# A change to a kernel

A Trainium2 kernel in Tile. Each change is traced through the code before it is run; then its result is given, and at the end why.

## The inputs

From the reference program:

~~~python
D_MODEL = 1024
BATCH = 1
SEQ = 256
DEPTH = 2
GRID_W = 64
CTX_LEN = 256
D_MIX = D_MODEL
N_HEADS_MLA = 8
QK_NOPE_DIM = 64
QK_ROPE_DIM = 32
QK_HEAD_DIM = QK_NOPE_DIM + QK_ROPE_DIM
V_HEAD_DIM = 64
Q_LORA_RANK = 384
KV_LORA_RANK = 256
D_ATTN = N_HEADS_MLA * V_HEAD_DIM
D_CONV = D_MIX // 4
CONV_WIDTH = 31
D_POOL = D_MIX // 4
POOL_WINDOWS = (2, 4, 8, 16)
POOL_GROUP_DIM = D_POOL // len(POOL_WINDOWS)
ROPE_THETA = 10000.0
Q_BLOCK = 128
OFF_Q = 0
OFF_KV = OFF_Q + Q_LORA_RANK
OFF_KR = OFF_KV + KV_LORA_RANK
OFF_CONV = OFF_KR + QK_ROPE_DIM
OFF_POOL = OFF_CONV + 2 * D_CONV
D_IN = OFF_POOL + D_POOL
N_GROUPS = 4
EXPERTS_PER_GROUP = 8
N_EXPERTS = N_GROUPS * EXPERTS_PER_GROUP
TOP_K_IN_GROUP = 2
D_EXPERT = D_MODEL // 4
LN_EPS = 1e-5
RMS_EPS = 1e-6
DEEPNORM_ALPHA = (2 * DEPTH) ** 0.25
DEEPNORM_BETA = (8 * DEPTH) ** -0.25
kernel_name = "hymba_mla_conformer_pool_hmoe_diffusion_trunk"
~~~

The reference program's inputs, by name, type and shape:

~~~text
x: float32 [1, 256, 1024]
c: float32 [1, 1024]
ctx: float32 [1, 256, 1024]
c_ctx: float32 [1024]
w_ada: float32 [2, 1024, 6144]
b_ada: float32 [2, 6144]
w_in: float32 [2, 1024, 1440]
g_q: float32 [2, 384]
w_uq: float32 [2, 384, 768]
g_kv: float32 [2, 256]
w_ukv: float32 [2, 256, 1024]
conv_w: float32 [2, 31, 256]
conv_b: float32 [2, 256]
conv_ln_g: float32 [2, 256]
conv_ln_b: float32 [2, 256]
pool_w: float32 [2, 4, 64, 64]
pool_scale: float32 [2, 256]
w_out: float32 [2, 1024, 1024]
ln1_g: float32 [2, 1024]
ln1_b: float32 [2, 1024]
w_router_group: float32 [2, 1024, 4]
b_router_group: float32 [2, 4]
w_router_expert: float32 [2, 1024, 32]
b_router_expert: float32 [2, 32]
w_gate: float32 [2, 32, 1024, 256]
w_up: float32 [2, 32, 1024, 256]
w_down: float32 [2, 32, 256, 1024]
ln2_g: float32 [2, 1024]
ln2_b: float32 [2, 1024]
~~~

## The kernel

This version passes the check below. Parts that the changes do not touch are left out, as marked.

~~~python
import math
from contextlib import ExitStack
import concourse.bass as bass
import concourse.tile as tile
from concourse import mybir
from concourse.bass import ds
from concourse._compat import with_exitstack
FT = mybir.dt.float32
FR = mybir.dt.float32r
BF = mybir.dt.bfloat16
I32 = mybir.dt.int32
AF = mybir.ActivationFunctionType
OP = mybir.AluOpType
AX = mybir.AxisListType
D = 1024
L = 2
E = 32
NG, EG = 4, 8
H = 8
DE = 256
LN_EPS, RMS_EPS = 1e-5, 1e-6
ALPHA = (2 * L) ** 0.25
QSCALE = 1.0 / math.sqrt(96.0)
CAP = 64
RING = 6
FILL = ((0, 1, 1, 1, 1, 3), (4, 0, 0, 0))
PA = (0, 1)
VP = (5, 7, 9)
SPG = ((2, 4, 6, 10, 12, 14, 16, 18, 20), (2, 4, 6, 10, 12, 14, 16, 20))
SHARE = (0, 1)
@with_exitstack
def trunk(ctx: ExitStack, tc: tile.TileContext, a, out, dbg=None, cap=CAP):
    nc = tc.nc
    V, S, G, T = nc.vector, nc.scalar, nc.gpsimd, nc.tensor
    MP = bass.MemoryType.PSUM
    def dump(name, ap):
        if dbg is not None and name in dbg:
            nc.gpsimd.dma_start(dbg[name], ap)
    per = ctx.enter_context(tc.tile_pool(name="per", bufs=1))
    dr = ctx.enter_context(tc.tile_pool(name="dr", bufs=1, space=bass.MemoryType.DRAM))
    plan = []
    def ada_src(l, sec):
        w = a["w_ada"][l, :, sec * D:(sec + 1) * D].rearrange("(p j) c -> p j c", j=8)
        for jp in range(4):
            plan.append((("ada", l, sec, jp), w[:, 2 * jp:2 * jp + 2, :], (2, D)))
    def in_src(l):
        w = a["w_in"][l].rearrange("(p j) c -> p j c", j=8)
        for n, c0 in (("a", 672), ("g", 928), ("p", 1184)):
            plan.append(((n, l), w[:, :, c0:c0 + 256], (8, 256)))
    def inq_src(l):
        w = a["w_in"][l].rearrange("(p j) c -> p j c", j=8)
        for h in range(2):
            plan.append((("q", l, h), w[:, 4 * h:4 * h + 4, 0:384], (4, 384)))
    def ink_src(l):
        w = a["w_in"][l].rearrange("(p j) c -> p j c", j=8)
        for h in range(2):
            plan.append((("k", l, h), w[:, 4 * h:4 * h + 4, 384:672], (4, 288)))
    def uq_src(l):
        w = a["uq"][l].rearrange("(p j) c -> p j c", j=3)
        for h in range(2):
            plan.append((("uq", l, h), w[:, :, 512 * h:512 * h + 512], (3, 512)))
    def ukv_src(l):
        plan.append((("ukv", l), a["w_ukv"][l].rearrange("(p j) c -> p j c", j=2), (2, 1024)))
    def out_src(l):
        w = a["w_out"][l].rearrange("(b p) c -> p b c", p=128)
        for hf in range(2):
            for bb in (1, 0):
                plan.append((("out", l, hf, bb), w[:, 4 * bb:4 * bb + 4, 512 * hf:512 * hf + 512], (4, 512)))
    def expert(nm, l, pick):
        if nm == "wd":
            return [pick(a["w_down"][l]).rearrange("o (p j) c -> p (o j) c", j=2)]
        h = int(nm[1])
        return [pick(a[w][l]).rearrange("o (p j) c -> p (o j) c", j=8)[:, 4 * h:4 * h + 4, :]
                for w in ("w_gate", "w_up")]
    def exp_src(l):
        def piece(nm, key, pick):
            plan.append(((nm,) + key, lambda: expert(nm, l, pick), (2, 1024)))
        def pair(nm, i):
            for e in (2 * i, 2 * i + 1):
                piece(nm, (l, e), lambda w, e=e: w[e:e + 1])
        def picked(nm):
            piece(nm, ("v",), lambda w: w[ds(extra[0], 1)])
# ... lines 83 to 102 left out
        for key in ((0, 3), (0, 4), (0, 5)) if l == 0 else ((1, 4),):
# ... lines 104 to 111 left out
    issued, done_n, live = [0], [0], {}
    free, retired, extra = [], [], []
    def slot(t):
        free.append(t)
        pump()
    def pump():
        while issued[0] < len(plan) and free:
# ... lines 119 to 133 left out
            issued[0] += 1
    def get(key):
        return live[key][0]
    def done(key):
        assert plan[done_n[0]][0] == key, (key, plan[done_n[0]][0])
        t = live.pop(key)[1]
        done_n[0] += 1
        if not any(t is r for r in retired):
            free.append(t)
        pump()
    cpk = per.tile([128, 17], FT, name="cpk")
# ... lines 145 to 147 left out
    x = per.tile([128, 4, D], FT, name="x")
    cr = per.tile([128, 2178], FT, name="cr")
    cst = cr[:, 0:1154]
    rw = cr[:, 1154:2178].rearrange("p (k c) -> p k c", k=4)
    def first_loads():
        for t in range(4):
            nc.sync.dma_start(x[:, t, :], a["x" if t < 2 else "ctx"][0, 128 * (t % 2):128 * (t % 2) + 128, :])
    for k in range(RING):
        slot(per.tile([128, 2048], FT, name=f"ring{k}"))
# ... lines 157 to 160 left out
    def small(l):
        nc.scalar.dma_start(rw, a["rpack"][l])
        pk = per.tile([128, 655], FT, tag="ppack", name="ppack")
        nc.scalar.dma_start(pk, a["ppack"][l])
        P = {"gq": pk[:, 0:3], "gkv": pk[:, 3:5], "prm": pk[:, 5:75].rearrange("p (b k) -> p b k", b=2),
             "plw": pk[:, 75:331].rearrange("p (b c) -> p b c", b=2),
             "wr": pk[:, 331:619].rearrange("p (j c) -> p j c", j=8), "brb": pk[:, 619:655], "rows": rw}
        return P
    iot = per.tile([128, 512], FT, name="iot")
    G.iota(iot, pattern=[[1, 512]], base=1, channel_multiplier=0, allow_small_or_imprecise_dtypes=True)
    tokid = per.tile([128, 4], FT, name="tokid")
    G.iota(tokid, pattern=[[128, 4]], base=1, channel_multiplier=1, allow_small_or_imprecise_dtypes=True)
    ident = per.tile([128, 128], FT, name="ident")
    V.tensor_scalar(ident, iot[:, :128], tokid[:, 0:1], None, op0=OP.is_equal)
    upper = per.tile([128, 128], BF, name="upper")
    V.tensor_scalar(upper, iot[:, :128], tokid[:, 0:1], None, op0=OP.is_gt)
    ones = per.tile([128, 128], BF, name="ones")
    V.memset(ones, 1.0)
    scw = per.tile([128, 8, 38], FT, name="scw")
    V.memset(scw, 0.0)
    sg = per.tile([128, 2, 8], FT, name="sg")
# ... lines 182 to 185 left out
    d4 = per.tile([128, 4], FT, name="d4")
    G.iota(d4, pattern=[[-1, 4]], base=4, channel_multiplier=0, allow_small_or_imprecise_dtypes=True)
    d8 = per.tile([128, 8], FT, name="d8")
    G.iota(d8, pattern=[[-1, 8]], base=8, channel_multiplier=0, allow_small_or_imprecise_dtypes=True)
    caps = per.tile([128, 7], FT, name="caps")
    G.iota(caps, pattern=[[cap, 7]], base=cap, channel_multiplier=0, allow_small_or_imprecise_dtypes=True)
    nhalf = per.tile([128, 8], FT, name="nhalf")
    V.memset(nhalf, -0.5)
    def rsqrt(dst, src, n):
        G.tensor_tensor(dst, src, nhalf[:, :n], op=OP.pow)
    def big(tag, shape, dt, name):
        return per.tile(shape, dt, tag=tag, name=name)
    def blocks(tag, n, m, dt, name):
        na = (2048 if tag[0] == "c" else 3072) // m
        out_ = []
        for part, k in (("a", min(n, na)), ("b", n - na)):
            if k > 0:
                t = big(tag + part, [128, k, m], dt, name + part)
                out_ += [t[:, i, :] for i in range(k)]
        return out_
    PLACE = {1: (0, 0), 4: (0, 1), 2: (0, 2), 5: (0, 3), 0: (1, 0), 3: (1, 1)}
# ... lines 207 to 209 left out
    def ada_mm(l, sec, ps, j0, j1):
        k = PLACE[sec][1]
        for jq in range(j0, j1):
            w = get(("ada", l, sec, jq))
            for jj in range(2):
                j = 2 * jq + jj
                for q in range(4):
                    T.matmul(ps[32 * q:32 * q + 32, :256], scw[:, j, 6 - 2 * k:38 - 2 * k],
                             w[:, jj, q * 256:q * 256 + 256], start=(j == 0), stop=(j == 7),
                             skip_group_check=True, tile_position=(0, 32 * q))
            done(("ada", l, sec, jq))
    def ada_add(l, sec, ps):
        kind = PLACE[sec][0]
        if (l, kind) not in raw:
            raw[l, kind] = per.tile([128, 256], FT, name=f"raw{l}{kind}")
            V.tensor_copy(raw[l, kind], ps[:, :256])
        else:
            V.tensor_tensor(raw[l, kind], raw[l, kind], ps[:, :256], op=OP.add)
    def ada(l, sec, psum):
        ps = psum()
        ada_mm(l, sec, ps, 0, 4)
        ada_add(l, sec, ps)
    def ada_scales(l, rows, e):
        A = per.tile([128, 256], FT, tag="Arow", name="Arow", bufs=1)
        e.tensor_tensor(A, raw[l, 0], rows[:, 0, :], op=OP.add)
        e.tensor_scalar(A, A, onecol, None, op0=OP.add)
        e.tensor_tensor(A, A, rows[:, 2, :], op=OP.mult)
        return A
    def ada_rows(l, rows):
        A = per.tile([128, 256], FT, tag="Arow", name="Arow", bufs=1)
        B = per.tile([128, 256], FT, tag="Brow", name="Brow", bufs=1)
        V.scalar_tensor_tensor(A, raw[l, 0], onecol, rows[:, 0, :], op0=OP.add, op1=OP.add)
        V.tensor_tensor(B, A, rows[:, 3, :], op=OP.mult)
        V.tensor_tensor(B, B, raw[l, 1], op=OP.add)
        V.tensor_tensor(B, B, rows[:, 1, :], op=OP.add)
        V.tensor_tensor(A, A, rows[:, 2, :], op=OP.mult)
        return A, B
    def ada_channels(A, B):
        out_ = []
        for src in (A, B):
            t = per.tile([128, 8, 32], FT, tag="chan", name="chan", bufs=2)
            V.transpose(t, src.rearrange("p (pl j) -> p j pl", j=8))
            out_.append(t)
        return out_
    def row_to_all(dst, src, r, q0, nq):
        v = src.rearrange("(q r) c -> r q c", r=32)[r:r + 1, q0:q0 + nq]
        nc.sync.dma_start(dst.rearrange("p (q c) -> p q c", q=nq), v.to_broadcast([128, nq, 256]))
    def stats_chain(st, mv, rstd, nmr):
        V.bn_aggr(mv, st)
        V.tensor_scalar(rstd, mv[:, 1:2], LN_EPS, None, op0=OP.add)
        rsqrt(rstd, rstd, 1)
        V.scalar_tensor_tensor(nmr, mv[:, 0:1], -1.0, rstd, op0=OP.mult, op1=OP.mult)
    def mixing(l, P, norm):
        nq = 4 if l == 0 else 2
        NQ = 128 * nq
        ns = nq // 2
        with ExitStack() as cs:
            sb = cs.enter_context(tc.tile_pool(name=f"A{l}", bufs=1, reuse_waits="tile"))
            pp = cs.enter_context(tc.tile_pool(name=f"PA{l}", bufs=8, space=MP, reuse_waits="tile"))
            def psum():
                return pp.tile([128, 512], FT, tag="p", name="p")
            def t2(dt, n=512):
                return sb.tile([128, n], dt, tag="t2", name="t2", bufs=11)
            def wtile(dt):
                return sb.tile([128, 1024], dt, tag="w", name="w", bufs=4)
            lo_n = [0]
            def wsplit(src, n, eng=None):
                hv, lv = (wtile(FR)[:, :n].rearrange("p (a b) -> p a b", a=src.shape[1]) for _ in range(2))
                h_, l_ = (v if len(src.shape) == 3 else v.rearrange("p a (b c) -> p a b c", b=src.shape[2])
                          for v in (hv, lv))
                S.activation(h_, src, AF.Copy)
                lo_n[0] += 1
                (eng or (G if lo_n[0] in SPG[l] else V)).tensor_tensor(l_, src, h_.bitcast(FT), op=OP.subtract)
                return hv, lv
            def mm3(ps, lh, ll, rh, rl, start, stop):
                T.matmul(ps, lh, rh, start=start, stop=False, skip_group_check=True)
                T.matmul(ps, lh, rl, start=False, stop=False, skip_group_check=True)
                T.matmul(ps, ll, rh, start=False, stop=stop, skip_group_check=True)
# ... lines 288 to 302 left out
            hw = per.tile([128, 2, 33], FT, name="hw", tag="hw")
            V.tensor_scalar(hw[:, :, 0:31], prm[:, :, 0:31], 0.5, None, op0=OP.mult)
            V.tensor_scalar(hw[:, :, 31:33], prm[:, :, 32:34], 0.5, None, op0=OP.mult)
            A_, B_ = ada_rows(l, rows)
# ... lines 307 to 335 left out
            def proj_block(src, c):
                wh, wl = wsplit(src[:, :, c * 128:(c + 1) * 128], 1024)
                ps = psum()
                for j in range(8):
                    T.matmul(ps[:, :NQ], wh[:, j, :], hTh[j][:, :NQ], start=(j == 0), stop=False)
                    T.matmul(ps[:, :NQ], wh[:, j, :], hTl[j][:, :NQ], start=False, stop=False)
                    T.matmul(ps[:, :NQ], wl[:, j, :], hTh[j][:, :NQ], start=False, stop=(j == 7))
                return ps
# ... lines 344 to 361 left out
            def conv_taps(b, k0, k1):
                acc = accs[b][:, :NQ].rearrange("p (s c) -> p s c", c=256)
                for k in range(k0, k1):
                    uk = us[b][:, k:k + 542].rearrange("p (s c) -> p s c", c=271)[:, :ns, :256]
                    if k == 0:
                        V.tensor_scalar(acc, uk, hw[:, b, 0:1], prm[:, b, 31:32], op0=OP.mult, op1=OP.add)
                    else:
                        V.scalar_tensor_tensor(acc, uk, hw[:, b, k:k + 1], acc, op0=OP.mult, op1=OP.add)
            pus = [pu_[:, b, :544] for b in range(2)]
            W = 544 if l == 0 else 272
# ... lines 372 to 422 left out
            def rms_T(pss, width, nj, g, dst=None):
                nb = len(pss)
                ss = sb.tile([128, 4], FT, tag="ss", name="ss", bufs=2)
# ... lines 426 to 450 left out
            kr = sb.tile([128, 4, 32], FT, tag="kr", name="kr")
# ... lines 452 to 478 left out
            kt2 = sb.tile([128, 4, 512], FT, tag="kt2", name="kt2")
            KT = [cv1[1][:, 512 * k:512 + 512 * k] for k in range(4)] + [kt2[:, k, :] for k in range(4)]
            QT = [cv0[k][:, o + NQ * e:o + NQ * e + NQ] for k, o in ((1, 0), (0, 1024), (0, 0), (1, 1024))
# ... lines 482 to 495 left out
            def k_pair(hp):
                ps = psum()
                cols = slice(128 * hp, 128 * hp + 128)
                for j in range(2):
                    for n, (x1, x2) in enumerate(((wkh, kT[j][0]), (wkh, kT[j][1]), (wkl, kT[j][0]))):
                        T.matmul(ps, x1[:, j, cols], x2, start=(j == 0 and n == 0), stop=(j == 1 and n == 2))
                S.activation(KT[2 * hp][0:64, :], ps[0:64, :], AF.Copy)
                V.tensor_copy(KT[2 * hp + 1][64:128, :], ps[64:128, :])
            def q_pair(hp):
# ... lines 505 to 516 left out
                if hp % 2:
                    done(("uq", l, hp // 2))
            for hp in range(4):
                k_pair(hp)
# ... lines 521 to 528 left out
            cst = sb.tile([128, 4, 6], FT, tag="cst", name="cst")
            cmv = sb.tile([128, 4, 2], FT, tag="cmv", name="cmv")
            crs = sb.tile([128, 4], FT, tag="crs", name="crs")
            cps = []
            for t in range(nq):
# ... lines 534 to 537 left out
                V.bn_aggr(cmv[:, t, :], cst[:, t, :])
                cps.append(ps)
            V.tensor_scalar(crs[:, :nq], cmv[:, :nq, 1], LN_EPS, None, op0=OP.add)
            rsqrt(crs[:, :nq], crs[:, :nq], nq)
            cns = []
            for t in range(nq):
                n = t2(FT)
                V.tensor_scalar(n[:, :256], cps[t][:, :256], cmv[:, t, 0:1], crs[:, t:t + 1],
                                op0=OP.subtract, op1=OP.mult)
                cns.append(n)
            for b in range(2):
                ps = psum()
# ... lines 550 to 561 left out
            PS, PN, PT = {}, {}, {}
            sm = sb.tile([128, 8, 3, 4], FT, tag="sm", name="sm")
            def scores(h):
# ... lines 565 to 567 left out
                for t in range(2):
                    ps = psum()
                    T.matmul(ps, QT[h][:, t * 128:(t + 1) * 128], KT[h], start=True, stop=True)
                    PS[h].append(ps)
                if nq == 4:
                    ps = psum()
                    for t in range(2):
                        T.matmul(ps[:, t * 256:(t + 1) * 256], QT[h][:, 256 + t * 128:384 + t * 128],
                                 KT[h][:, 256:512], start=True, stop=True, skip_group_check=True)
                    PS[h].append(ps)
                for t in range(2):
                    V.tensor_reduce(sm[:, h, 0, t:t + 1], PS[h][t], op=OP.max, axis=AX.X)
# ... lines 580 to 596 left out
            def p_T(h):
                PT[h] = []
                for c in range(2):
# ... lines 600 to 607 left out
                    else:
                        V.tensor_copy(o, ps)
                    PT[h].append(o)
                if nq == 4:
                    ps = psum()
# ... lines 613 to 617 left out
                    S.activation(o, ps, AF.Copy)
                    PT[h].append(o)
            def pv(h):
                ps = psum()
# ... lines 622 to 638 left out
            def out_part(hf, bi):
                if bi == 0:
                    ops[hf] = [psum() for _ in range(nq)]
                bb = 1 - bi
                w = get(("out", l, hf, bb))
                parts = [wsplit(w[:, 2 * b2:2 * b2 + 2, :], 1024, V) for b2 in range(2)]
                order = [(b2, t) for b2 in range(2) for t in range(nq)]
                if hf == 1 and bi == 1:
                    order = [(b2, t) for t in range(nq) for b2 in range(2)]
                for b2, t in order:
                    wh, wl = parts[b2]
                    for k in range(2):
                        b = 4 * bb + 2 * b2 + k
                        mm3(ops[hf][t], mixh[b][:, t * 128:(t + 1) * 128], mixl[b][:, t * 128:(t + 1) * 128],
                            wh[:, k, :], wl[:, k, :], bi == 0 and b2 == 0 and k == 0,
                            bi == 1 and b2 == 1 and k == 1)
                done(("out", l, hf, bb))
            def bc_row(src, r, dst=None):
                tl = dst or [t2(FT) for _ in range(2)]
                for hf in range(2):
                    row_to_all(tl[hf], src, r, 2 * hf, 2)
                return tl
            def to_dram(r, nm):
                d = dr.tile([128, 256], FT, tag=nm, name=nm)
                nc.sync.dma_start(d, r)
                return d
            wrs, brs = [], []
            def router(A_, B_):
                cA, cB = ada_channels(A_, B_)
                wb = sb.tile([128, ns, 324], FT, tag="wb", name="wb")
# ... lines 669 to 672 left out
                for s in range(ns):
                    w_ = wb[:, s, 0:288].rearrange("p (j c) -> p j c", j=8)
                    V.tensor_tensor(w_, P["wr"], cA[:, :, SC2 + s:SC2 + s + 1].to_broadcast([128, 8, 36]), op=OP.mult)
                    wrs.append(w_)
                brs.append(wb[:ns, 0, 288:324])
                return cA, cB
            fill = {0: (0, 3), 2: (0, 4), 4: (0, 5)} if l == 0 else {2: (1, 4)}
# ... lines 680 to 682 left out
            for h in range(H):
# ... lines 684 to 696 left out
                if h == 5:
                    A_, B_ = ada_rows(l, rows)
                    dA = to_dram(A_, "dA")
            cA, cB = router(A_, B_)
            if l:
# ... lines 702 to 704 left out
                for t in range(nq):
                    for hf in range(2):
                        xs = x[:, t, hf * 512:(hf + 1) * 512]
                        V.scalar_tensor_tensor(xs, xs, ALPHA, lg_[0][hf], op0=OP.mult, op1=OP.mult)
                        V.scalar_tensor_tensor(xs, lg_[1][hf], ALPHA, xs, op0=OP.mult, op1=OP.add)
            gate = [bc_row(dA, G1 + s) for s in range(ns)]
            if ns == 2:
                dB = to_dram(B_, "dB")
                kt2 = sb.tile([128, 4, 512], FT, tag="kt2", name="kt2")
                ga = [bc_row(dA, SC2 + s, [kt2[:, 2 * s + k, :] for k in range(2)]) for s in range(ns)]
                be = [bc_row(dB, SC2 + s) for s in range(ns)]
            st = sb.tile([128, 4, 2, 6], FT, tag="st", name="st")
            for hf in range(2):
# ... lines 718 to 727 left out
                if hf == 0:
                    out_part(1, 0)
            h2h, h2l = (blocks(b, nq, D, FR, "h2") for b in ("c0", "c1"))
            lg = per.tile([128, 4, 36], FT, tag="lg", name="lg")
            h2_, hT_ = (blocks(b, nq, D, FT, "hn") for b in ("b0", "b1"))
            def exact(t):
                h2 = x[:, t, :]
                if ns == 2:
                    h2 = h2_[t]
                    for hf in range(2):
                        cols = slice(hf * 512, (hf + 1) * 512)
                        V.tensor_tensor(h2[:, cols], x[:, t, cols], ga[t // 2][hf], op=OP.mult)
                        (G if t in PA else V).tensor_tensor(h2[:, cols], h2[:, cols], be[t // 2][hf], op=OP.add)
                S.activation(h2h[t], h2, AF.Copy)
                (G if t % 2 else V).tensor_tensor(h2l[t], h2, h2h[t].bitcast(FT), op=OP.subtract)
            for t in range(nq):
                mv = sb.tile([128, 4], FT, tag="mv", name="mv", bufs=4)
# ... lines 745 to 748 left out
            def fill_ada(n):
                for _ in range(min(n, len(todo))):
                    l_, s_, j = todo.pop(0)
                    if j == 0:
                        held[s_] = psum()
                    ada_mm(l_, s_, held[s_], j, j + 1)
# ... lines 755 to 776 left out
            def rt(shape, nm):
                n = math.prod(shape)
                v = scr[:, so[0]:so[0] + n]
                so[0] += n
                if len(shape) == 2:
                    v = v.rearrange("p (a b) -> p a b", a=shape[0])
                elif len(shape) == 3:
                    v = v.rearrange("p (a b c) -> p a b c", a=shape[0], b=shape[1])
                return v
            def keep_(shape, nm, dt=FT):
                return per.tile([128] + shape, dt, tag=f"r_{nm}", name=nm)
# ... lines 788 to 809 left out
            for k in range(2):
# ... lines 811 to 818 left out
                if k == 0:
                    V.scalar_tensor_tensor(e8, ok, -3.0e38, e8, op0=OP.mult, op1=OP.add)
                o.append(ok)
                m.append(mk)
            m8 = rt([nb, 8], "m8")
            V.tensor_tensor(m8, o[0], o[1], op=OP.add)
# ... lines 825 to 858 left out
            C = keep_([nb, 4, 8], "C")
            G.tensor_tensor(C, g1b, c8[:, :, None, :].to_broadcast([128, nb, 4, 8]), op=OP.mult)
            info = keep_([nb, 16, 6], "info", FR)
            Cp = C.rearrange("p b g (i s) -> p b (g i) s", s=2)
            G.tensor_copy(info[:, :, :, 0], tokid[:, :nb, None].to_broadcast([128, nb, 16]))
# ... lines 864 to 876 left out
    def moe(l, h2h, h2l, mod, pos, cnt, C, info, dA):
        last = l == L - 1
        nb = 4 if l == 0 else 2
        ns = nb // 2
        with ExitStack() as cs:
            sb = cs.enter_context(tc.tile_pool(name=f"M{l}", bufs=1, reuse_waits="tile"))
            pp = cs.enter_context(tc.tile_pool(name=f"PM{l}", bufs=1, space=MP, reuse_waits="tile"))
            def pbank(tag):
                return pp.tile([128, 512], FT, tag=tag, name=tag, bufs=2)
            def gu_bank():
                return pp.tile([128, 512], FT, tag="gu", name="gu", bufs=2)
            def rt(shape, nm, dt=FT):
                return sb.tile([128] + shape, dt, tag=f"r_{nm}", name=nm)
            O_h, O_l = (big(b + "a", [128, 3, D], FR, "O") for b in ("b0", "b1"))
            xt_ = sb.tile([128, 8, 256], FT, tag="xt", name="xt")
            XTS = ([xt_[:, 0:4, :], xt_[:, 4:8, :]],
                   [big(b + "b", [128, 4, 256], FT, "xt") for b in ("b0", "b1")])
            GT, IW, XT, O = {}, {}, {}, {}
            def onehot(posv, n, tag="g"):
                g = sb.tile([128, nb, n, 64], FR, tag=tag, name=tag, bufs=1)
                V.tensor_tensor(g, iot[:, None, None, :64].to_broadcast([128, nb, n, 64]),
                                posv[:, :, :, None].to_broadcast([128, nb, n, 64]), op=OP.is_equal)
                return g.rearrange("p b s k -> p b (s k)")
            def slots(key, g, c0, infov):
                pi = pbank("y")
                for t in range(nb):
                    T.matmul(pi[:, :6], g[:, t, c0:c0 + 128], infov[:, t, :], start=(t == 0), stop=(t == nb - 1))
                iw = sb.tile([128, 8], FT, tag="iw", name="iw", bufs=4)
                S.activation(iw[:, :6], pi[:, :6], AF.Copy)
                V.tensor_tensor(iw[0:64, 6:7], iw[0:64, 1:2], iw[0:64, 3:4], op=OP.add)
                V.tensor_tensor(iw[64:128, 6:7], iw[64:128, 2:3], iw[64:128, 4:5], op=OP.add)
                IW[key] = iw
                gt = sb.tile([128, nb * 128], FR, tag="gt", name="gt", bufs=4)
                V.tensor_scalar(gt, iot[:, :nb * 128], iw[:, 0:1], None, op0=OP.is_equal)
                GT[key] = gt
            def gather(key, g, n, part):
                if key != "v":
                    XT[key] = XTS[key % 2]
                ps = pbank("x")
                for jj in range(2):
                    j = 2 * part + jj
                    for t in range(nb):
                        for k, h2 in enumerate((h2h, h2l)):
                            T.matmul(ps[:, jj * 256:jj * 256 + n], h2[t][:, j::8], g[:, t, :n],
                                     start=(t == 0 and k == 0), stop=(t == nb - 1 and k == 1), skip_group_check=True)
                o_, i_ = XT[key][part // 2][:, 2 * (part % 2):2 * (part % 2) + 2, :n], ps.rearrange("p (j c) -> p j c", j=2)[:, :, :n]
                if ns == 1:
                    for jj in range(2):
                        j = 2 * part + jj
                        sc_, sh_ = (m[:, j, SC2:SC2 + 1] for m in mod)
                        if jj:
                            S.activation(o_[:, jj], i_[:, jj], AF.Identity, bias=sh_, scale=sc_)
                        else:
                            V.tensor_scalar(o_[:, jj], i_[:, jj], sc_, sh_, op0=OP.mult, op1=OP.add)
                elif part % 2:
                    S.activation(o_, i_, AF.Copy)
                else:
                    V.tensor_copy(o_, i_)
            def half(gu, xt, o0, ws, h, halves):
                for j in range(4 * h, 4 * h + 4):
                    for s in halves:
                        T.matmul(gu[64 * s:64 * s + 64, :].rearrange("p (g c) -> p g c", g=2),
                                 xt[h][:, j % 4, o0 + 64 * s:o0 + 64 * s + 64],
                                 ws[s].rearrange("p g (j c) -> p g j c", j=4)[:, :, j % 4, :],
                                 start=(j == 0), stop=(j == 7), skip_group_check=True, tile_position=(0, 64 * s))
            def hidden(gu, R, tag="hd"):
                th = sb.tile([128, 256], FT, tag="th", name="th", bufs=1)
                hd = sb.tile([128, 256], FT, tag=tag, name="hd", bufs=1)
                S.activation(th[:R], gu[:R, 0:256], AF.Tanh, scale=0.5)
                V.scalar_tensor_tensor(hd[:R], th[:R], 1.0, gu[:R, 0:256], op0=OP.add, op1=OP.mult)
                V.tensor_tensor(hd[:R], hd[:R], gu[:R, 256:512], op=OP.mult)
                return hd
            def hid_T(hd, R):
                ps = pbank("y")
                for k in range(2):
                    T.transpose(ps[:, k * 128:k * 128 + R], hd[:R, k::2], ident[:R, :R])
                ht = sb.tile([128, 2, 128], FT, tag="ht", name="ht", bufs=1)
                S.activation(ht[:, :, :R], ps[:, :256].rearrange("p (k c) -> p k c", k=2)[:, :, :R], AF.Copy)
                return ht
            def down(key, ht, ws, halves, oh, ol, R):
                w = IW[key][:R, 6:7]
                for hf in range(2):
                    cols = slice(hf * 512, (hf + 1) * 512)
                    ps = pbank("d")
                    for k in range(2):
                        for s in halves:
                            T.matmul(ps[64 * s:64 * s + 64, :], ht[:, k, 64 * s:64 * s + 64],
                                     ws[s][:, k, cols], start=(k == 0), stop=(k == 1),
                                     skip_group_check=True, tile_position=(0, 64 * s))
                    S.activation(oh[:R, cols], ps[:R], AF.Copy, scale=w)
                    V.scalar_tensor_tensor(ol[:R, cols], ps[:R], w, oh[:R, cols].bitcast(FT),
                                           op0=OP.mult, op1=OP.subtract)
            def scatter(t, items, R, eng=(G, G), halves=(0, 1)):
                n = len(items)
                for hf in halves:
                    cols = slice(hf * 512, (hf + 1) * 512)
                    ps = pbank("y")
                    for i, key in enumerate(items):
                        for k in range(2):
                            T.matmul(ps, GT[key][:R, t * 128:(t + 1) * 128], O[key][k][:R, cols],
                                     start=(i == 0 and k == 0), stop=(i == n - 1 and k == 1))
                    tm = sb.tile([128, 512], FT, tag="tm", name="tm", bufs=3)
                    V.tensor_tensor(tm, ps, g2[t // 2][hf], op=OP.mult)
                    eng[hf].tensor_tensor(x[:, t, cols], x[:, t, cols], tm, op=OP.add)
            NP = E // 2
            def ln_rows(c0, n):
                r_ = [sb.tile([128, 256 * n], FT, tag="lnb", name="lnb", bufs=2) for _ in range(2)]
                for t_, r in zip(r_, (LN1G, LN1B)):
                    row_to_all(t_, a["rpack"][l, :, 2, :], r, c0, n)
                return r_
            def residual(r_, c0, n):
# ... lines 988 to 991 left out
                for t in range(nb):
                    e, xs = G if t % 2 else V, x[:, t, cols]
                    if ns == 2:
                        e.tensor_tensor(xs, xs, r_[0], op=OP.mult)
                        e.tensor_tensor(xs, xs, r_[1], op=OP.add)
                    else:
                        V.scalar_tensor_tensor(xs, xs, ALPHA, r_[0], op0=OP.mult, op1=OP.mult)
                        V.scalar_tensor_tensor(xs, r_[1], ALPHA, xs, op0=OP.mult, op1=OP.add)
            def gate2():
                n = 2 * ns
                tl = [sb.tile([128, 256 * n], FT, tag="lnb", name="lnb", bufs=2) for _ in range(2)]
                for k, t_ in enumerate(tl):
                    row_to_all(t_, dA, G2 + k * (ns - 1), 2 * k * (2 - ns), n)
                v = [t_[:, 512 * hf:512 * hf + 512] for t_ in tl for hf in range(ns)]
                return [v[2 * s_:2 * s_ + 2] for s_ in range(ns)]
            r_ = ln_rows(0, 2 * ns)
            more_ = sb.tile([128, 2048], FT, tag="slot", name="slot")
            slot(more_)
            def hot(q):
                return onehot(pos[:, :, 4 * q:4 * q + 4], 4)
            g_ = hot(0)
            ov = sb.tile([128, 32, (128 * nb) // cap - 1], FT, tag="xv", name="ov")
# ... lines 1014 to 1020 left out
            def left():
                V.tensor_scalar(rem, cnt, -float(cap), None, op0=OP.add)
                V.tensor_scalar(posr, pos, -float(cap), None, op0=OP.add)
            def number(ei):
                return nc.values_load(ei[0:1, 0:1], min_val=0, max_val=E - 1)
            def pick():
                e1, mx1, ei, d32 = rt([32], "e1"), rt([1], "mx1"), rt([1], "ei", I32), rt([32], "d32")
                V.tensor_scalar(d32, iot[:, 0:32], -1.0, 33.0, op0=OP.mult, op1=OP.add)
                V.tensor_reduce(mx1, rem, op=OP.max, axis=AX.X)
                V.tensor_scalar(e1, rem, mx1, None, op0=OP.is_equal)
                V.tensor_tensor(e1, e1, d32, op=OP.mult)
                V.tensor_reduce(mx1, e1, op=OP.max, axis=AX.X)
                V.tensor_scalar(e1, e1, mx1, None, op0=OP.is_equal)
                V.tensor_scalar(mx1, mx1, -1.0, 32.0, op0=OP.mult, op1=OP.add)
                V.tensor_copy(ei, mx1)
                return e1, ei
            def weights(ei, ws):
                ev = number(ei)
                for nm, v in zip(("g0", "g1", "wd"), ws):
                    src = expert(nm, l, lambda w: w[ds(ev, 1)])
                    n = 2 // len(src)
                    for k, w in enumerate(src):
                        nc.gpsimd.dma_start(v[:, k * n:k * n + n].rearrange("p a (j c) -> p (a j) c", c=w.shape[2]), w)
            def pass_in(e1, xs):
                eb = e1[:, None, :].to_broadcast([128, nb, 32])
                t32, pv2, wv = rt([nb, 32], "t32"), rt([nb, 2], "pv2"), rt([nb, 1], "wv")
                inf = rt([nb, 6], "inf", FR)
                V.memset(pv2, 0.0)
                V.tensor_tensor(t32, posr, eb, op=OP.mult)
                V.tensor_reduce(pv2[:, :, 0], t32, op=OP.add, axis=AX.X)
                V.tensor_tensor(t32, C.rearrange("p b g e -> p b (g e)"), eb, op=OP.mult)
                V.tensor_reduce(wv[:, :, 0], t32, op=OP.add, axis=AX.X)
                for k in (0, 5):
                    V.tensor_copy(inf[:, :, k], tokid[:, :nb])
                for k in (1, 2):
                    V.tensor_copy(inf[:, :, k:k + 1], wv)
                for k in (3, 4):
                    V.tensor_tensor(inf[:, :, k:k + 1], wv, inf[:, :, 1:2].bitcast(FT), op=OP.subtract)
                V.scalar_tensor_tensor(rem, e1, -float(cap), rem, op0=OP.mult, op1=OP.add)
                V.scalar_tensor_tensor(posr, eb, -float(cap), posr, op0=OP.mult, op1=OP.add)
                go = onehot(pv2, 2, "go")
                slots("o", go, 0, inf)
                for part in range(4):
                    gather(xs, go, 64, part)
            def pass_hidden(w0, w1, xs):
                gu = gu_bank()
                for h, w in enumerate((w0, w1)):
                    half(gu, XT[xs], 0, [w], h, (0,))
                return hidden(gu, 64, "xv")
            def pass_out(hd, wd, oh, ol):
                ht = hid_T(hd, 64)
                down("o", ht, [wd], (0,), oh, ol, 64)
                O["o"] = (oh, ol)
                for t in range(nb):
                    scatter(t, ("o",), 64)
            def xv_rows():
                xv = sb.tile([128, 8, 64], FT, tag="xv", name="xv")
                XT["v"] = [xv[:, 0:4, :], xv[:, 4:8, :]]
            st = sb.tile([128, 4, 2, 6], FT, tag="st", name="st")
            def sum_up():
                for t in range(nb):
                    for hf in range(2):
                        V.bn_stats(st[:, t, hf, :], x[:, t, hf * 512:(hf + 1) * 512])
            def further(n0):
                with tc.If(nov > n0):
                    if n0 == 0:
                        left()
                    with tc.For_i(0, nov - n0, 1):
                        e1, ei = pick()
                        ws = [big(b + "a", [128, 2, 1024], FT, "wv") for b in ("b0", "b1")]
                        ws.append(sb.tile([128, 2, D], FT, tag="xt", name="wd"))
                        weights(ei, ws)
                        oh, ol = (big(b + "b", [128, D], FR, "ov") for b in ("b0", "b1"))
                        xv_rows()
                        pass_in(e1, "v")
                        pass_out(pass_hidden(ws[0], ws[1], "v"), ws[2], oh, ol)
                    sum_up()
            if last:
                left()
                e1_, ei_ = pick()
                extra.append(number(ei_))
                xv_rows()
                slot(sb.tile([128, 2048], FT, tag="fw", name="fw"))
            def part_half(gu, i, h):
                es = [(f"g{h}", l, e) for e in (2 * i, 2 * i + 1)]
                half(gu, XT[i // 2], 128 * (i % 2), [get(e) for e in es], h, (0, 1))
                for e in es:
                    done(e)
                return gu
            def pair_slots(q):
                for k in range(2):
                    slots(2 * q + k, g_, 128 * k, info[:, :, 2 * q + k, :])
            units = []
            def scatters(n):
                for _ in range(min(n, len(units))):
                    t, hf, keys = units.pop(0)
                    scatter(t, keys, 128, halves=(hf,))
            order = ExitStack()
            order.enter_context(tc.manual_schedule(engines={mybir.EngineType.PE}))
            for part in range(4):
                gather(0, g_, 256, part)
            pair_slots(0)
            g_ = hot(1)
            gu_next = part_half(gu_bank(), 0, 0)
            for i in range(NP):
                q, odd = divmod(i, 2)
                more = q + 1 < NP // 2
                if i == NP - 2 and not last:
                    retired.append(more_)
                es = (2 * i, 2 * i + 1)
                gu = gu_next
                hd = hidden(part_half(gu, i, 1), 128)
                def feed(k):
                    if more:
                        gather(q + 1, g_, 256, 2 * odd + k)
                if odd:
                    scatters(nb // 2)
                else:
                    feed(0)
                ht = hid_T(hd, 128)
                if odd:
                    feed(0)
                if i + 1 < NP:
                    gu_next = part_half(gu_bank(), i + 1, 0)
                if odd:
                    scatters(nb // 2)
                    feed(1)
                oh, ol = O_h[:, i % 3, :], O_l[:, i % 3, :]
                down(i, ht, [get(("wd", l, e)) for e in es], (0, 1), oh, ol, 128)
                for e in es:
                    done(("wd", l, e))
                O[i] = (oh, ol)
                if not odd:
                    scatters(nb // 2)
# ... lines 1155 to 1160 left out
                if i < ns - 1 + 2 * (2 - ns):
                    c0, n = 2 * i, 2 * ns
                    residual(r_, c0, n)
                    if ns == 1 and i == 0:
                        r_ = ln_rows(2, 2)
                    else:
                        g2 = gate2()
                if odd and more:
                    units += [(t, hf, (i - 1, i)) for t in range(nb) for hf in range(2)]
                if last and i == VP[0]:
                    pass_in(e1_, "v")
                if last and i == VP[1]:
                    hv = pass_hidden(get(("g0", "v")), get(("g1", "v")), "v")
                    done(("g0", "v"))
                    done(("g1", "v"))
                if last and i == VP[2]:
                    pass_out(hv, get(("wd", "v")), O_h[:, (i + 1) % 3, :], O_l[:, (i + 1) % 3, :])
                    done(("wd", "v"))
            order.close()
            for hf in range(2):
                for t in range(nb):
                    scatter(t, (NP - 2, NP - 1), 128, eng=(V, G), halves=(hf,))
            sum_up()
            if last:
                fw = sb.tile([128, 2, D], FT, tag="fw", name="fw")
                for k, r in enumerate((LN2G, LN2B)):
                    row_to_all(fw[:, k, :], a["rpack"][l, :, 2, :], r, 0, 4)
            else:
                ada(1, 2, lambda: pbank("x"))
            further(1 if last else 0)
            mv = per.tile([128, 4, 4], FT, tag="mvx", name="mvx")
            for t in range(nb):
                stats_chain(st[:, t], mv[:, t, 0:2], mv[:, t, 2:3], mv[:, t, 3:4])
            if last:
                for t in range(nb):
                    for hf in range(2):
                        cols = slice(hf * 512, (hf + 1) * 512)
                        o_t = sb.tile([128, 512], FT, tag="tm", name="o_t", bufs=3)
# ... lines 1199 to 1206 left out
                        nc.sync.dma_start(out[0, t * 128:(t + 1) * 128, cols], o_t)
        return lambda t: S.activation(x[:, t, :], x[:, t, :], AF.Identity, bias=mv[:, t, 3:4], scale=mv[:, t, 2:3])
    norm = None
    for l in range(L):
        if dbg is not None and "stop" in dbg and dbg["stop"] <= 2 * l:
            return
        P = small(l)
        r = mixing(l, P, norm)
        if dbg is not None and "stop" in dbg and dbg["stop"] <= 2 * l + 1:
            return
        norm = moe(l, *r)
_INS = ["x", "c", "ctx", "c_ctx", "w_ada", "b_ada", "w_in", "g_q", "w_uq", "g_kv", "w_ukv", "conv_w", "conv_b",
        "conv_ln_g", "conv_ln_b", "pool_w", "pool_scale", "w_out", "ln1_g", "ln1_b", "w_router_group",
        "b_router_group", "w_router_expert", "b_router_expert", "w_gate", "w_up", "w_down", "ln2_g", "ln2_b"]
_DIRECT = ["x", "ctx", "w_ada", "w_in", "w_ukv", "w_out", "w_gate", "w_up", "w_down"]
# ... lines 1222 to 1246 left out
        def put(t, r, row):
            rp[l, r::32, t, :] = row.reshape(4, 256)
# ... lines 1249 to 1271 left out
def _shape_constants():
# ... lines 1273 to 1276 left out
    def ang(p):
        v = p.astype(np.float32)[:, None] * inv[None, :].astype(np.float32)
        return np.concatenate([v, v], -1)
    g = np.concatenate([ang(t // gw), ang(t % gw)], -1)
    sign = np.tile(np.concatenate([-np.ones(8), np.ones(8)]), 2).astype(np.float32)
# ... lines 1282 to 1300 left out
def kernel(**inputs):
# ... lines 1302 to 1308 left out
    for k, v in vals.items():
        arrays[f"in_{k}_dram"] = v
        args[k] = nc.dram_tensor(f"in_{k}_dram", v.shape, _mybir.dt.from_np(v.dtype), kind="ExternalInput").ap()
    out = nc.dram_tensor("out_0_dram", (1, 256, D), FT, kind="ExternalOutput").ap()
# ... lines 1313 to 1317 left out
~~~

## The check

Each version is built for the chip and then run in the instruction-level simulator with its race detector on. The run must end, and the outputs must be finite and agree with the reference within bounds. A version can fail by a data race, a semaphore race, a deadlock, NaN or inf, wrong values, a read of memory that it has not written, or a refusal by the build. The simulator fills memory that was never written with NaN and refuses most reads of bytes that still belong to an earlier tile. Tile gives a tile its slot at its first write; tiles of one tag take their slots in the order in which the code first writes them, while other ready work may be reordered; a deadlock over slots is found when the kernel is built.

## Change 1, to the kernel above

~~~diff
--- before.py
+++ after.py
@@ -1041,7 +1041,7 @@
                     n = 2 // len(src)
                     for k, w in enumerate(src):
                         nc.gpsimd.dma_start(v[:, k * n:k * n + n].rearrange("p a (j c) -> p (a j) c", c=w.shape[2]), w)
-            def pass_in(e1, xs):
+            def pass_in(e1):
                 eb = e1[:, None, :].to_broadcast([128, nb, 32])
                 t32, pv2, wv = rt([nb, 32], "t32"), rt([nb, 2], "pv2"), rt([nb, 1], "wv")
                 inf = rt([nb, 6], "inf", FR)
@@ -1060,19 +1060,15 @@
                 V.scalar_tensor_tensor(posr, eb, -float(cap), posr, op0=OP.mult, op1=OP.add)
                 go = onehot(pv2, 2, "go")
                 slots("o", go, 0, inf)
-                for part in range(4):
-                    gather(xs, go, 64, part)
+                return go
             def pass_hidden(w0, w1, xs):
                 gu = gu_bank()
                 for h, w in enumerate((w0, w1)):
                     half(gu, XT[xs], 0, [w], h, (0,))
                 return hidden(gu, 64, "xv")
-            def pass_out(hd, wd, oh, ol):
-                ht = hid_T(hd, 64)
+            def pass_out(ht, wd, oh, ol):
                 down("o", ht, [wd], (0,), oh, ol, 64)
                 O["o"] = (oh, ol)
-                for t in range(nb):
-                    scatter(t, ("o",), 64)
             def xv_rows():
                 xv = sb.tile([128, 8, 64], FT, tag="xv", name="xv")
                 XT["v"] = [xv[:, 0:4, :], xv[:, 4:8, :]]
@@ -1092,8 +1088,12 @@
                         weights(ei, ws)
                         oh, ol = (big(b + "b", [128, D], FR, "ov") for b in ("b0", "b1"))
                         xv_rows()
-                        pass_in(e1, "v")
-                        pass_out(pass_hidden(ws[0], ws[1], "v"), ws[2], oh, ol)
+                        go = pass_in(e1)
+                        for part in range(4):
+                            gather("v", go, 64, part)
+                        pass_out(hid_T(pass_hidden(ws[0], ws[1], "v"), 64), ws[2], oh, ol)
+                        for t in range(nb):
+                            scatter(t, ("o",), 64)
                     sum_up()
             if last:
                 left()
@@ -1115,6 +1115,34 @@
                 for _ in range(min(n, len(units))):
                     t, hf, keys = units.pop(0)
                     scatter(t, keys, 128, halves=(hf,))
+            kept, steps = {}, {}
+            def step(i, place, f):
+                steps.setdefault((i, place), []).append(f)
+            def run(i, place):
+                for f in steps.get((i, place), ()):
+                    f()
+            def one_pass():
+                def v_in():
+                    kept["go"] = pass_in(e1_)
+                def v_hidden():
+                    kept["hd"] = pass_hidden(get(("g0", "v")), get(("g1", "v")), "v")
+                    done(("g0", "v"))
+                    done(("g1", "v"))
+                def v_T():
+                    kept["ht"] = hid_T(kept["hd"], 64)
+                def v_out():
+                    pass_out(kept["ht"], get(("wd", "v")), O_h[:, (VP[2] + 1) % 3, :], O_l[:, (VP[2] + 1) % 3, :])
+                    done(("wd", "v"))
+                step(VP[0], "end", v_in)
+                step(VP[1], "end", v_hidden)
+                step(VP[2], "hidden", v_T)
+                step(VP[2], "end", v_out)
+                for k in range(4):
+                    step(VP[0] + 1 + k // 2, ("hidden", "turned")[k % 2], lambda k=k: gather("v", kept["go"], 64, k))
+                    step(VP[2] + 1, ("hidden", "turned")[k % 2],
+                         lambda k=k: scatter(k // 2, ("o",), 64, halves=(k % 2,)))
+            if last:
+                one_pass()
             order = ExitStack()
             order.enter_context(tc.manual_schedule(engines={mybir.EngineType.PE}))
             for part in range(4):
@@ -1137,7 +1165,9 @@
                     scatters(nb // 2)
                 else:
                     feed(0)
+                run(i, "hidden")
                 ht = hid_T(hd, 128)
+                run(i, "turned")
                 if odd:
                     feed(0)
                 if i + 1 < NP:
@@ -1167,15 +1197,7 @@
                         g2 = gate2()
                 if odd and more:
                     units += [(t, hf, (i - 1, i)) for t in range(nb) for hf in range(2)]
-                if last and i == VP[0]:
-                    pass_in(e1_, "v")
-                if last and i == VP[1]:
-                    hv = pass_hidden(get(("g0", "v")), get(("g1", "v")), "v")
-                    done(("g0", "v"))
-                    done(("g1", "v"))
-                if last and i == VP[2]:
-                    pass_out(hv, get(("wd", "v")), O_h[:, (i + 1) % 3, :], O_l[:, (i + 1) % 3, :])
-                    done(("wd", "v"))
+                run(i, "end")
             order.close()
             for hf in range(2):
                 for t in range(nb):
~~~

### Trace

1. The diff, hunk by hunk.
 - `pass_in(e1)` loses its `xs` argument and its four `gather` calls, and returns `go` (tag "go", bufs=1).
 - `pass_out` takes a finished `ht` instead of `hd`, and loses its `hid_T` and its `scatter` loop.
 - The loop body in `further` calls gather, `hid_T`, `pass_out` and scatter explicitly, in the former order.
 - New `kept`, `steps`, `step`, `run` and `one_pass` are added. They schedule `v_in` (end of 5), four gathers (trips 6 and 7), `v_hidden` (end of 7), `v_T` (trip 9, "hidden"), `v_out` (end of 9) and four scatter halves (trip 10 or later, to be counted).
 - `run(i, "hidden")` goes before `ht = hid_T(hd, 128)`, and `run(i, "turned")` goes after it.
 - The three `if last and i == VP[...]` blocks become `run(i, "end")`.
 Tags touched, among others: "go", "xv", "ht", "gt", "iw", "tm"; PSUM tags "x", "y", "d", "gu".

2. The runtime-loop hunk. In `further`, the sequence is `go = pass_in(e1)`, four gathers to "v", `pass_hidden`, `hid_T(...,64)`, `down`, then `scatter` for every t with both halves by default. The instructions and operands equal the former ones in the former order. Only one `ht` lives between `hid_T` and `down`. This hunk closes.

3. Step positions with VP = (5, 7, 9) and `last` (nb=2, ns=1, NP=16). For k=0..3, the gather place is `5 + 1 + k // 2`, that is 6, 6, 7, 7, at hidden, turned, hidden, turned. The scatters are at `9 + 1` = 10 for every k. For k=0 and 2 the place is "hidden", and for k=1 and 3 it is "turned". The arguments are t = 0, 0, 1, 1 and halves 0, 1, 0, 1. All four (t, hf) pairs for nb=2 are covered once. The lambda for scatter binds `k=k`. No unit is lost or doubled.

4. Are the xv rows complete before `v_hidden`? Parts 0..3 write `XT["v"][part // 2][:, 2 * (part % 2):...]`, so all eight j rows are written by trip 7 "turned". `v_hidden` runs at the end of trip 7, where `half` reads both h=0 and h=1. The name "v" was set by `xv_rows()` before `one_pass()`. The writes precede the reads under the same tile. This closes.

5. Does `go` survive until trip 7? It is tag "go", bufs=1. The next "go" tile is in `further`, after the loop. `g_` uses tag "g", another slot. This closes as well.

6. Does the output buffer of the pass survive until trip 10? `v_out` writes `O_h[:, (9 + 1) % 3, :]`, index 1. At trip 10, `oh, ol = O_h[:, i % 3, :]` is index 10 % 3 = 1 too. The scatters that read index 1 are issued at trip 10 "hidden" and "turned", both ahead of `down(i, ht, ...)` of trip 10. The later ScalarE and VectorE writes therefore follow the reads in the code, and Tile tracks that write-after-read. The earlier holder of index 1 is item 7, whose units (6, 7) are appended at the end of trip 7. There are four units (two t, two hf), popped by `scatters(1)`: once in trip 8, twice in trip 9, once in trip 10 after `down`. Popped in order, the list puts t=0 hf 0 in trip 8, t=0 hf 1 and t=1 hf 0 in trip 9, and t=1 hf 1 in trip 10, provided nothing is left over from before.

7. That count needs one more look: does the last unit of (6, 7) read index 1 after `v_out` has overwritten it? In trip 8, an even trip, `if not odd: scatters(nb // 2)` pops 1. In trip 9, an odd trip, `scatters(nb // 2)` stands twice, so it pops 2. Together that is 3 of 4 unless the left-out lines 1155 to 1160 pop another. The old code had `v_out`'s write at this same place, at the end of trip 9, and the diff leaves that write in place, so this hazard is not introduced here. Whether the left-out lines hold a fourth pop cannot be told, and nothing rests on it.

8. The `ht` tile. `hid_T` has
 `ht = sb.tile([128, 2, 128], FT, tag="ht", name="ht", bufs=1)`
 and writes it with `S.activation(ht[:, :, :R], ...)`. There is one slot. In the old code, `pass_out` did `hid_T` and at once `down`, after trip 9's own `down(i, ht, ...)`, so two `ht` tiles never overlapped. Question: do they overlap now?
 Trip 9 by hand:
 - `run(9, "hidden")` calls `v_T`: `kept["ht"] = hid_T(kept["hd"], 64)`. The tile, here htV, takes the only "ht" slot at its ScalarE copy, once trip 8's `down` has released it.
 - `ht = hid_T(hd, 128)` makes ht9, same tag. Its ScalarE copy is its first write and needs the slot that htV holds.
 - `gu_next`, scatters and feed follow.
 - `down(9, ht, ...)`: matmuls with `ht[:, k, 64 * s:...]` read ht9.
 - `run(9, "end")` calls `v_out`: `pass_out(kept["ht"], ...)`, whose `down("o", ht, [wd], (0,), ...)` matmuls read htV. These are htV's last readers.

9. Is the circle closed? The release of htV waits for the matmuls of `down("o")`. Ht9's copy waits for that release. `down(9)` waits for ht9's copy. PE runs under `order.enter_context(tc.manual_schedule(engines={mybir.EngineType.PE}))`, opened before the loop and closed by `order.close()` after it, so PE keeps the order of the code, and `down("o")` stands behind `down(9)`. The Trainium skill also states that matmuls start and complete in program order. So `down("o")` waits for `down(9)`, which waits for ht9, which waits for `down("o")`.

10. Could something let it out? Rearranging ScalarE does not help, since ht9 cannot be written before htV within one tag, and htV is written first in the code. A second slot does not exist: bufs=1 holds for both calls, and both pass through the same `sb.tile` line. Even without the fixed PE order, the "d" banks (bufs=2) are first written in code order, and the two of `down(9)` precede those of `down("o")`. No data-dependent branch is involved; `last` is true for l=1, so `one_pass()` always registers `v_T` and `v_out`.

11. Remaining places, briefly. GT["o"] now lives until trip 10 instead of the end of trip 9, in a tag of four slots; the calls to `pair_slots` inside the loop are left out, so nothing is concluded. For the retained transpose, `hid_T` for R=64 writes `ps[:, k * 128:k * 128 + 64]` and copies `[:, :, :64]`; shapes fit `down` with `halves` (0,).

12. Weighing. The gathers, the xv rows and the scatter coverage close. The single "ht" slot held by `kept["ht"]` across trip 9's own transpose gives a wait cycle on every schedule, and it lies in the slot allocation, so it should appear when the kernel is built, before any values exist. The forecast is a deadlock.

Verdict before the run: it deadlocks (chance of passing: 3 in 100).

### Result

The version deadlocked.

~~~text
DeadlockException: Deadlock detected!
Tile fw_8177 (needed by I-8178, InstDMACopy from kernel.py::256) is waiting for a slot of tag 'fw' (without tag= or offset=, a tile's tag is its name) of pool 'M1' (bufs=1); all of that tag's slots are held by fw_6461.
Tile g_7608 (needed by I-7609, InstTensorTensor from kernel.py::897) is waiting for a slot of tag 'g' (without tag= or offset=, a tile's tag is its name) of pool 'M1' (bufs=1); all of that tag's slots are held by g_7389.
Tile ht_7528 (needed by I-7529, InstActivation from kernel.py::954) is waiting for a slot of tag 'ht' (without tag= or offset=, a tile's tag is its name) of pool 'M1' (bufs=1); all of that tag's slots are held by ht_7523.
If the tiles on a line above must be live at the same time, raise bufs= for their tag or give some of them another tag.
  line 1335, in kernel: with tile.TileContext(nc) as tc:
~~~

## Trying a fix

Steps 8 and 9 found this fault: `ht_7528`, written by I-7529, waits for the only "ht" slot, held by `ht_7523` from `v_T`. One repair is to keep `kept["ht"]` outside that tag; "xv" is free once `kept["hd"]` is transposed. The "g" and "fw" waits are likely consequences.

~~~diff
--- before.py
+++ after.py
@@ -947,9 +947,9 @@
                 V.tensor_tensor(hd[:R], hd[:R], gu[:R, 256:512], op=OP.mult)
                 return hd
-            def hid_T(hd, R):
+            def hid_T(hd, R, tag="ht"):
                 ps = pbank("y")
                 for k in range(2):
                     T.transpose(ps[:, k * 128:k * 128 + R], hd[:R, k::2], ident[:R, :R])
-                ht = sb.tile([128, 2, 128], FT, tag="ht", name="ht", bufs=1)
+                ht = sb.tile([128, 2, 128], FT, tag=tag, name="ht", bufs=1)
                 S.activation(ht[:, :, :R], ps[:, :256].rearrange("p (k c) -> p k c", k=2)[:, :, :R], AF.Copy)
                 return ht
@@ -1130,5 +1130,5 @@
                     done(("g1", "v"))
                 def v_T():
-                    kept["ht"] = hid_T(kept["hd"], 64)
+                    kept["ht"] = hid_T(kept["hd"], 64, "xv")
                 def v_out():
                     pass_out(kept["ht"], get(("wd", "v")), O_h[:, (VP[2] + 1) % 3, :], O_l[:, (VP[2] + 1) % 3, :])
~~~

The transposes read `kept["hd"]` into PSUM before the copy takes its "xv" slot, so no circle forms there, and trip 9's own transpose has "ht" to itself. The tile holds 256 floats against 512 of the xv rows, so space does not grow. The remaining risk is a second wait on the "gt" slots, since GT["o"] now lives into trip 10 and the in-loop `pair_slots` calls are left out. By the likely placement, earlier keys free enough slots. Chance of passing: 87 in 100.

The patched version passed the check.

The run confirms that the copy can take the "xv" slot after the transposes, which it must follow anyway, so the patch cures the fault for the check and adds no order in trip 9. No part of the change is given up, and no other printed place needs mending. The forecast's "By the likely placement" guessed at left-out lines; the pass shows no deadlock there. The patched version was not run on a chip.

## Why change 1 failed

The deciding rule comes from the code and from Tile's slot rule: with `bufs=1`, a tile keeps the slot until its last reader, and that reader may not stand behind work that needs the next tile of the tag.

The `bufs=1` line stands in the passing kernel too. There each `hid_T` reached its `down` before the next `hid_T`, as `pass_out` did both.

On a chip. The build stops while the instructions are being ordered, so no program exists and nothing reaches a chip.

The trace in hindsight. The forecast of a deadlock was right, and by the true cause. Steps 8 and 9 decided it.

Step 6's placing of the pops of units (6, 7) is false, though the verdict does not rest on it: it puts the last pop in trip 10 after `down`. The passing kernel writes index 1 in `pass_out` at the end of trip 9 and again in `down` of trip 10, both ahead of such a pop, so a read there would find another item's rows. The printed lines pop three units per two trips while four are appended. Since that kernel passes, the left-out lines very likely hold the fourth pop that step 7 says cannot be told.

Step 11 left the longer life of `GT["o"]` open, because the in-loop `pair_slots` calls are not printed. The deadlocked build could not clear that doubt. The patched version keeps the longer life and the four slots of tag "gt", and it passed, so the doubt is settled for the check.

To carry over. When a change moves the step that fills a tile away from the step that last reads it, list the other tiles of that tag first written in between. If they and the held tile outnumber the slots of `bufs`, check whether anything makes the held tile's last reader wait for a use of a tile that still needs a slot: a fixed engine order, a data dependency, or the slots of another tag, as with the "d" banks of step 10.
